# A change to a kernel

A Trainium2 kernel in raw Bass. Each change is traced through the code before it is run; then its result is given, and at the end why.

## The inputs

From the reference program:

~~~python
D_MODEL = 1024
BATCH = 1
SEQ = 512
DEPTH = 1
GLA_HEADS = 4
GLA_DK = 128
GLA_DV = 128
GLA_RANK = 16
GLA_TAU = 16.0
GLA_CHUNK = 64
CONV_CH = D_MODEL // 2
CONV_K = 3
SWA_Q_HEADS = 8
SWA_KV_HEADS = 2
SWA_HEAD_DIM = 64
SWA_WINDOW = 128
D_FF = 2816
FFN_CONV_K = 3
N_BRANCH = 3
EPS = 1e-6
MIX_SIZES = (
    GLA_HEADS * GLA_DK,
    GLA_HEADS * GLA_DK,
    GLA_HEADS * GLA_DV,
    GLA_HEADS * GLA_DV,
    GLA_RANK,
    CONV_CH,
    CONV_CH,
    CONV_CH,
    SWA_Q_HEADS * SWA_HEAD_DIM,
    SWA_KV_HEADS * SWA_HEAD_DIM,
    SWA_KV_HEADS * SWA_HEAD_DIM,
    N_BRANCH * D_MODEL,
)
D_IN_TOTAL = sum(MIX_SIZES)
DEPTH_2 = 2
ATTN_HEADS = 8
ATTN_HEAD_DIM = 64
ATTN_WIDTH = ATTN_HEADS * ATTN_HEAD_DIM
IDX_HEADS = 4
IDX_HEAD_DIM = 64
MAX_TOPK = 256
Q_BLOCK = 128
HGRN_HEADS = 4
HGRN_KEY_DIM = 128
HGRN_VAL_DIM = 128
HGRN_F_WIDTH = HGRN_HEADS * HGRN_KEY_DIM
HGRN_WIDTH = HGRN_HEADS * HGRN_VAL_DIM
HGRN_CHUNK = 64
D_FF_2 = -(-8 * D_MODEL // (3 * 256)) * 256
def setup_inputs(seed=0):
    out = dict(first_inputs(seed))
    for name, value in second_inputs(seed + 1).items():
        if name != "x":
            out[name + "_2"] = value
    return out
def setup_inputs(seed=0):
    import zlib
    import numpy as np
    out = dict(_drawn_inputs(seed))
    spreads = {}
    factors = {'gla_b_alpha': 8.0,
     'gla_norm_g': 7.172,
     'swa_sinks': 8.0,
     'g_ffn': 3.686,
     'norm_mix_2': 5.458,
     'norm_ffn_2': 4.767,
     'q_norm_2': 8.0,
     'k_norm_2': 8.0,
     'hgrn_norm_2': 8.0,
     'hgrn_lower_bound_2': 6.152}
    for name, (base, spread) in spreads.items():
        noise = np.random.default_rng([zlib.crc32(name.encode()), seed]).standard_normal(out[name].shape)
        drawn = base * np.exp(spread * noise) if base else spread * noise
        out[name] = __import__('jax').numpy.asarray(drawn.astype(out[name].dtype))
    for name, factor in factors.items():
        out[name] = (out[name] * factor).astype(out[name].dtype)
    return out
~~~

## The kernel

This version passes the check below. Parts that the changes do not touch are left out, as marked.

~~~python
from contextlib import ExitStack
import concourse.bass as bass
from concourse import mybir
import numpy as np
F32 = mybir.dt.float32
F32R = mybir.dt.float32r
I32 = mybir.dt.int32
U8 = mybir.dt.uint8
ALU = mybir.AluOpType
ACT = mybir.ActivationFunctionType
AX = mybir.AxisListType.X
P = 128
T = 512
NT = T // P
# ... lines 15 to 28 left out
AH = 8
HD = 64
LAYERS = 2
TOPK = 128
LEVELS = 7
NEG = -1.0e30
TAKEN = -3.0e38
# ... lines 36 to 55 left out
K_ID, K_BLK, K_ROT, K_CAUS, K_DIST, K_INV = 0, 128, 256, 384, 512, 768
N_CONST = 769
N_SUM = LEVELS + 2
class Semaphores:
    def __init__(self, sem):
# ... lines 61 to 76 left out
        self.pair_full = sem("pair_full")
        self.pair_free0 = sem("pair_free0")
# ... lines 79 to 115 left out
        self.g_split = sem("g_split")
        self.b_hi = sem("b_hi")
        self.branch_ready = sem("branch_ready")
        self.qk_done = sem("qk_done")
# ... lines 120 to 126 stand in the diff
        self.pv_read = sem("pv_read")
        self.r_root = sem("r_root")
        self.r_normed = sem("r_normed")
        self.rope_done = sem("rope_done")
# ... lines 131 to 144 left out
        self.dve_chain = sem("dve_chain")
# ... lines 146 to 199 left out
CORE_UNITS = NT * H // 2
SIDE_CORE_1 = 2 * 3 * 4 + 2 * 4 + 4 + 1
SIDE_CORE_2 = 4 * 6 + 4 + 4 + 2 * 4
MERGE_STEPS = 2 * (4 + 4 + 4)
SIDE_POST_1 = (4, 8)
SIDE_POST_2 = (4, 4)
# ... lines 206 to 212 stand in the diff
BARE_MIX_1, BARE_CONV, BARE_MIX_2, BARE_FFN = 2, 4, 4, 2
SHADOW = {(2, False): (2, 6), (4, False): (2, 2, 2, 2), (4, True): (0, 2, 3, 3)}
def core_steps(total, unit, slot):
    second = 2 if total >= 5 * CORE_UNITS else 1
    return (1, second, share(total - (3 + second) * CORE_UNITS, CORE_UNITS, unit), 1, 1)[slot]
def share(total, parts, i):
    return total * (i + 1) // parts - total * i // parts
def build_program(nc, a, out):
# ... lines 221 to 223 left out
    with ctx:
# ... lines 225 to 233 left out
        tmp = [sb(f"tmp{i}", [P, 2, T]) for i in range(4)]
# ... lines 235 to 247 left out
        sinks = sb("sinks", [P, AH])
        iw = sb("iw", [P, NT, 4])
        ident, blk, rot = const[:, K_ID:K_ID + P], const[:, K_BLK:K_BLK + P], const[:, K_ROT:K_ROT + P]
        causal = const[:, K_CAUS:K_CAUS + P]
        dist = const[:, K_DIST:K_DIST + 2 * P]
        psum = ctx.enter_context(nc.psum_tensor("psum", [P, 8, T], F32))
        pair = [psum[:, 0:2, :], psum[:, 2:4, :]]
        X = [psum[:, 4 + b, :] for b in range(4)]
        X4 = psum[:, 4:8, :]
        arena = (nc.sbuf_base + 31) // 32 * 32
        def at(name, kib, shape, dt=F32):
            return nc.alloc_sbuf_tensor_at(name, shape, dt, offset=arena + int(kib * 1024))
        wl = [nc.alloc_sbuf_tensor_at(f"wl{i}", [P, 2048], F32R, offset=ring + 8192 * i) for i in range(3)]
        brh = [at(f"brh{b}", k, [P, MC, T], F32R) for b, k in enumerate((0, 63, 16))]
        brl = [at(f"brl{b}", k + 8, [P, MC, T], F32R) for b, k in enumerate((0, 63, 16))]
# ... lines 263 to 265 left out
        gv = at("gv", 24, [P, NT, MIX])
# ... lines 267 to 278 left out
        sv = at("sv", 61, [P, NT, P])
        aq = at("aq", 49, [P, MC, T])
        ak = at("ak", 57, [P, MC, T])
        av = at("av", 65, [P, NT, MIX])
        iq = at("iq", 73, [P, 2, T])
        ik = at("ik", 77, [P, T])
        qk_pair = [aq[:, 0:2, :], aq[:, 2:4, :], ak[:, 0:2, :], ak[:, 2:4, :]]
        score1 = at("score1", 46, [P, 2 * P])
        score2 = at("score2", 40, [P, 3 * P])
# ... lines 288 to 300 stand in the diff
        fh = [at(f"fh{i}", 32 * i, [P, 8, T], F32R) for i in range(2)]
        fl = [at(f"fl{i}", 32 * i + 16, [P, 8, T], F32R) for i in range(2)]
        vh = at("vh", 32, [P, DC, T], F32R)
        vl = at("vl", 48, [P, DC, T], F32R)
        vl_first = at("vl_first", 16, [P, DC, T], F32R)
        root = at("root", 65, [P, T])
        scale = at("scale", 67, [P, T])
# ... lines 308 to 310 left out
        xtok = nc.alloc_sbuf_tensor_at("xtok", [P, NT, D], F32, offset=ul_at)
# ... lines 312 to 316 left out
        S = Semaphores(lambda name: ctx.enter_context(nc.semaphore(name)))
# ... lines 318 to 325 left out
            def up(self, sem, by=1):
                self.at[sem.name] = self.at.get(sem.name, 0) + by
                return self.at[sem.name]
        def take_on(side, steps):
            for _ in range(steps):
                next(side)
# ... lines 332 to 338 left out
        def _(pe):
            t = Turns()
            n = Place()
            mm = nc.tensor.matmul
# ... lines 343 to 351 left out
            def products(dst, terms, first, last):
                todo = [xy for h, l, r, q in terms for xy in ((h, r), (h, q), (l, r))]
                for i, (x, y) in enumerate(todo):
                    ins = mm(dst, x, y, start=first and i == 0, stop=last and i == len(todo) - 1)
# ... lines 356 to 486 left out
            def core_chunked(side, total):
                def turn_logs(u):
                    m, hp = u // 2, u % 2
                    for i in range(2):
                        ins = nc.tensor.transpose(X[0][:, i * P:(i + 1) * P], lg[:, 2 * hp + i, m * P:(m + 1) * P], ident)
# ... lines 492 to 495 left out
                for u in range(CORE_UNITS):
# ... lines 497 to 500 left out
                    for i in range(2):
                        mm(X[1 + i], lth[:, u % 2, i, :], csum[:], start=True, stop=False)
                        ins = mm(X[1 + i], ltl[:, u % 2, i, :], csum[:], start=False, stop=True)
# ... lines 504 to 508 left out
                    take_on(side, core_steps(total, u, 0) + core_steps(total, u, 1))
# ... lines 510 to 513 left out
                    for i in range(2):
                        ins = nc.tensor.transpose(X[0][:, i * P:(i + 1) * P], cdec[:, i, C_REST, :], ident)
                    ins.then_inc(S.kd_T, 1)
                    for c0, keys, queries in ((0, C_LEVEL, C_LEVEL), (2 * P, C_KEY, C_QUERY)):
                        pe.wait_ge(S.lev_ready, t.up(S.lev_ready))
                        for i in range(2):
                            ins = mm(X[3][:, c0 + i * P:c0 + (i + 1) * P], cdec[:, i, keys, :], cdec[:, i, queries, :],
                                     start=True, stop=True)
                    ins.then_inc(S.att_done, 1)
                    take_on(side, core_steps(total, u, 2) + core_steps(total, u, 3))
                    pe.wait_ge(S.pairs_done, t.up(S.pairs_done))
                    pe.wait_ge(S.kdt_done, t.up(S.kdt_done))
                    for i in range(2):
                        h = 2 * hp + i
                        ins = mm(X[0][:, i * P:(i + 1) * P], gv[:, m, h * P:(h + 1) * P], attT[:, i, :], start=True, stop=(m == 0))
                        if m > 0:
                            ins = mm(X[0][:, i * P:(i + 1) * P], state[:, h, :], cdec[:, i, C_CUM, :], start=False, stop=True)
                    ins.then_inc(S.out_done, 1)
                    for i in range(2):
                        h = 2 * hp + i
                        ins = mm(X[1][:, i * P:(i + 1) * P], kdt[:, i, :], gv[:, m, h * P:(h + 1) * P], start=True, stop=True)
                    ins.then_inc(S.kv_done, 1)
                    take_on(side, core_steps(total, u, 4))
# ... lines 537 to 539 left out
            def core_post(side, side_steps):
                for j in range(2):
                    finish(project(uh, ul))
                    pe.wait_ge(S.g_square, t.up(S.g_square))
                    for i in range(2):
                        ins = mm(X[i], ones[:], tmp[1][:, i, :], start=True, stop=True)
                    ins.then_inc(S.g_summed, 1)
# ... lines 547 to 590 stand in the diff
                    dst = new_pair()
                    for i in range(2):
                        half = slice(HD * i, HD * (i + 1))
                        ins = mm(dst[:, i, 0:(m + 1) * P], iq[half, j, m * P:(m + 1) * P], ik[half, 0:(m + 1) * P],
                                 start=True, stop=True)
                    ins.then_inc(S.pair_full, 1)
# ... lines 597 to 621 left out
            def side_core_1():
# ... lines 623 to 626 left out
                for m in range(NT):
                    ins = nc.tensor.transpose(dst[:, 0, m * P:(m + 1) * P], tmp[0][:, 0, m * P:(m + 1) * P], ident)
                ins.then_inc(S.pair_full, 1)
                yield
            def turn(src, ready=None):
# ... lines 632 to 636 left out
                for i in range(src.shape[1]):
                    ins = mm(dst[:, i, :], rot, src[:, i, :], start=True, stop=True)
                ins.then_inc(S.pair_full, 1)
            def side_core_2():
                for j in range(4):
# ... lines 642 to 648 left out
                    for i in range(2):
                        ins = mm(dst[:, i, :], blk, tmp[0][:, i, :], start=True, stop=True)
# ... lines 651 to 665 left out
                mm(dst[:, 0, :], rot, ik[:], start=True, stop=True).then_inc(S.pair_full, 1)
# ... lines 667 to 721 left out
            for i in range(2 * NT):
                m, half = i // 2, i % 2
# ... lines 724 to 729 left out
        def _(sp):
            sp.dma_start(const[:], a["c_const"]).then_inc(S.ident_in, 16)
            for p, (src, nk, width) in enumerate(panels):
# ... lines 733 to 735 left out
                if p == 0:
                    for half in range(2):
                        cols = slice(D // 2 * half, D // 2 * (half + 1))
                        sp.dma_start(xtok[:, :, cols], a["x"][0].rearrange("(n p) d -> p n d", p=P)[:, :, cols]).then_inc(x_in[half], 16)
# ... lines 740 to 745 left out
            sp.wait_ge(S.out_stored, 16 * NT)
# ... lines 747 to 756 left out
        def _(act):
# ... lines 758 to 760 left out
            def ahead(end=n_panels, done=0):
                while n.hi < end and (n.hi < 3 or panel_end[n.hi - 3] < n.q + done):
# ... lines 763 to 765 left out
                    nc.scalar.copy(wh[p % 3][:, 0:nk * width], raw[p % 3][:, 0:nk * width]).then_inc(S.hi_done, 1)
# ... lines 767 to 783 left out
            def passed(steps):
                yield from wait_steps(steps - 1)
# ... lines 786 to 795 left out
            def squares(g, first=False, final=None):
# ... lines 797 to 803 left out
                def high(s):
                    for c in (2 * s, 2 * s + 1):
                        fn(vh[:, c, :], xT[:, c, :], ACT.Copy, scale=g(c)).then_inc(S.v_hi, 1)
# ... lines 807 to 833 left out
            def roots(bare, final=False, turns=None):
                act.wait_ge(S.n_summed, t.up(S.n_summed))
                fn(root[:], X[0], ACT.Sqrt, bias=small[:, 0:1], scale=1.0 / D).then_inc(S.n_root, 1)
                if final:
                    act.wait_ge(S.n_ratio, t.up(S.n_ratio))
                    fn(root[:], scale[:], ACT.Sqrt, bias=small[:, 0:1], scale=1.0 / D).then_inc(S.n_root, 1)
                n.bare = bare
                return shadow(turns or SHADOW[bare, final])
            def shadow(turns):
                c = 0
                for turn in turns:
                    for _ in range(turn):
                        act.wait_ge(S.n_normed, t.up(S.n_normed))
                        nc.scalar.copy(uh[:, c, :], normed[:, c % 2, :]).then_inc(S.n_hi, 1)
                        c += 1
                    yield
            def soft(src, dst, b=None):
                if b is None:
                    fn(dst, src, ACT.Abs).then_inc(S.act_chain, 1)
                else:
                    fn(dst[:, 0, :], src[:, 0, :], ACT.Abs, bias=b[:, 0:1])
                    fn(dst[:, 1, :], src[:, 1, :], ACT.Abs, bias=b[:, 1:2]).then_inc(S.act_chain, 1)
                act.wait_ge(S.act_chain, t.up(S.act_chain))
                fn(dst, dst, ACT.Exp, scale=-1.0).then_inc(S.act_chain, 1)
                act.wait_ge(S.act_chain, t.up(S.act_chain))
                return fn(dst, dst, ACT.Ln, bias=1.0)
            def core(scale, side, total):
                def copy_logs(u):
                    act.wait_ge(S.lg_T, t.up(S.lg_T))
                    fn(lth[:, u % 2, :, :], X[0][:, 0:2 * P].rearrange("p (h f) -> p h f", h=2), ACT.Copy,
                       scale=scale).then_inc(S.lt_hi, 1)
                copy_logs(0)
                for u in range(CORE_UNITS):
                    for i in range(2):
# ... lines 868 to 870 left out
                        fn(dec[:, i, :, :].rearrange("p (b l) t -> p b (l t)", b=3), X4[:, 1:4, 0:3 * P],
                           ACT.Exp).then_inc(S.dec_done, 1)
# ... lines 873 to 876 left out
                    nc.scalar.copy(kdt[:], X[0][:, 0:2 * P].rearrange("p (h f) -> p h f", h=2)).then_inc(S.kdt_done, 1)
                    for slot in (2, 3, 4):
                        take_on(side, core_steps(total, u, slot))
                finish(side)
            def core_chunked(scale, side, total):
                def copy_logs(u):
                    act.wait_ge(S.lg_T, t.up(S.lg_T))
                    fn(lth[:, u % 2, :, :], X[0][:, 0:2 * P].rearrange("p (h f) -> p h f", h=2), ACT.Copy,
                       scale=scale).then_inc(S.lt_hi, 1)
                copy_logs(0)
                for u in range(CORE_UNITS):
                    act.wait_ge(S.sums_done, t.up(S.sums_done))
                    fn(cdec[:, :, 0:4, :].rearrange("p h l t -> p h (l t)"), X4[:, 1:3, :], ACT.Exp)
                    fn(cdec[:, :, C_KEY, :], X4[:, 1:3, C_QUERY * P:(C_QUERY + 1) * P], ACT.Exp,
                       scale=-1.0).then_inc(S.dec_done, 1)
                    if u + 1 < CORE_UNITS:
                        copy_logs(u + 1)
                    take_on(side, core_steps(total, u, 0) + core_steps(total, u, 1))
                    act.wait_ge(S.kd_T, t.up(S.kd_T))
                    nc.scalar.copy(kdt[:], X[0][:, 0:2 * P].rearrange("p (h f) -> p h f", h=2)).then_inc(S.kdt_done, 1)
                    for slot in (2, 3, 4):
                        take_on(side, core_steps(total, u, slot))
                finish(side)
            def mean_square(x, src, scale, signal):
                fn(x, src, ACT.Identity, bias=small[:, 0:1], scale=scale).then_inc(signal, 1)
# ... lines 902 to 904 left out
            def inverse_root(y):
                fn(y, y, ACT.Exp, scale=-0.5).then_inc(S.act_chain, 1)
                act.wait_ge(S.act_chain, t.up(S.act_chain))
                return fn(tmp[3][:], y, ACT.Square)
            def core_post(side, side_steps):
                act.wait_ge(S.out_read, t.up(S.out_read, CORE_UNITS))
                for j in range(2):
                    heads = slice(2 * j, 2 * j + 2)
# ... lines 913 to 925 left out
                    nc.scalar.copy(brh[0][:, heads, :], tmp[3][:]).then_inc(S.b_hi, 1)
                    take_on(side, side_steps[j])
            def indexed(m):
                for j in range(2):
                    kk = (m + 1) * P
                    src = next_pair()
                    act.wait_ge(S.pair_full, n.q)
                    if j > 0:
                        act.wait_ge(S.i_scored, t.up(S.i_scored))
# ... lines 935 to 963 stand in the diff
                    nc.scalar.copy(brh[2][:, 2 * j:2 * j + 2, :], src[:, 2 * j:2 * j + 2, :]).then_inc(S.b_hi, 1)
            def halve(s):
                act.wait_ge(S.y_added, t.up(S.y_added))
                fn(uh[:, 2 * s:2 * s + 2, :], merged[:, 2 * s:2 * s + 2, :], ACT.Copy, scale=0.5).then_inc(S.m_hi, 1)
            def merge(gates, last=False):
                for j in range(2):
                    for i in range(2):
# ... lines 971 to 975 left out
                        fn(gates[i][:], src, ACT.Tanh, scale=0.5).then_inc(pair_free[(n.q - 1) % 2], 1)
# ... lines 977 to 989 left out
            def ffn(conv, opened, g=None, final=None):
                for step, third in FFN_STEPS:
# ... lines 992 to 999 left out
                    for i in range(i0, i0 + THIRDS[third]):
                        if conv:
                            for part in range(2):
# ... lines 1003 to 1005 left out
                                for c in range(2):
                                    ch = part * FC + 2 * i + c
                                    ins = fn(tmp[part][:, c, :], src[:, c, :], ACT.Copy, scale=fconv[:, 2, ch:ch + 1])
# ... lines 1009 to 1027 left out
                        nc.scalar.copy(fh[third % 2][:, c:c + 2, :], tmp[2][:]).then_inc(S.f_hi, 1)
            def side_core_1():
                for j in range(2):
# ... lines 1031 to 1034 left out
                    nc.scalar.copy(brh[1][:, 2 * j:2 * j + 2, :], tmp[3][:]).then_inc(S.b_hi, 1)
# ... lines 1036 to 1145 left out
            for l in range(LAYERS):
                opened = roots(BARE_MIX_2, l == 0)
                for j in range(2):
# ... lines 1149 to 1154 left out
                    if l == 0:
                        fn(ta[:], src, ACT.Abs).then_inc(S.act_chain, 1)
                        fn(gk[:, 2 * j:2 * j + 2, :], src, ACT.Sigmoid, scale=-1.0).then_inc(pair_free[(n.q - 1) % 2], 1)
                        act.wait_ge(S.act_chain, t.up(S.act_chain))
                        ahead(done=1)
                    else:
                        fn(ta[:], src, ACT.Sigmoid)
                        fn(tb[:], src, ACT.Sigmoid, scale=-1.0).then_inc(pair_free[(n.q - 1) % 2], 1)
# ... lines 1163 to 1170 left out
                if l == 0:
                    for j in range(2):
                        fn(tmp[2 * j][:], tmp[2 * j][:], ACT.Exp, scale=-1.0).then_inc(S.act_chain, 1)
                    for j in range(2):
                        act.wait_ge(S.act_chain, t.up(S.act_chain))
                        fn(tmp[2 * j][:], tmp[2 * j][:], ACT.Ln, bias=1.0).then_inc(S.soft_done, 1)
# ... lines 1177 to 1190 left out
        def _(dve):
# ... lines 1192 to 1200 left out
            def passed(steps):
                yield from wait_steps(steps - 1)
# ... lines 1203 to 1207 left out
            def gather(s, final=False):
                dve.wait_ge(S.n_square, t.up(S.n_square))
                for b in range(2 if final else 1):
                    a = tmp[s % 2 + 2 * b]
                    signal = S.dve_chain if final and b == 0 else S.n_part
                    if s == 0:
                        v.tensor_tensor(sqsum[:, b, :], a[:, 0, :], a[:, 1, :], ALU.add).then_inc(signal, 1)
                    else:
                        v.tensor_tensor(sqsum[:, b, :], sqsum[:, b, :], a[:, 0, :], ALU.add).then_inc(S.dve_chain, 1)
                        dve.wait_ge(S.dve_chain, t.up(S.dve_chain))
                        v.tensor_tensor(sqsum[:, b, :], sqsum[:, b, :], a[:, 1, :], ALU.add).then_inc(signal, 1)
# ... lines 1219 to 1226 left out
            def full(clipped=None):
                dve.wait_ge(S.pair_full, n.q)
                if n.bare:
# ... lines 1230 to 1232 left out
                    v.tensor_tensor(src, src, scale[:].unsqueeze(1).to_broadcast([P, 2, T]), ALU.mult).then_inc(signal, 1)
# ... lines 1234 to 1237 left out
            def roots(g, bare, final=False):
                dve.wait_ge(S.n_root, t.up(S.n_root))
                first = scale1 if final else scale
                v.reciprocal(first[:], root[:]).then_inc(S.dve_chain, 1)
                dve.wait_ge(S.dve_chain, t.up(S.dve_chain))
                if final:
                    v.tensor_tensor(scale[:], X[1], scale1[:], ALU.mult).then_inc(S.dve_chain, 1)
                    dve.wait_ge(S.dve_chain, t.up(S.dve_chain))
                    v.tensor_tensor(scale[:], scale[:], scale1[:], ALU.mult).then_inc(S.n_ratio, 1)
                    dve.wait_ge(S.n_ratio, t.up(S.n_ratio))
                    dve.wait_ge(S.n_root, t.up(S.n_root))
                    v.reciprocal(root[:], root[:]).then_inc(S.dve_chain, 1)
                    dve.wait_ge(S.dve_chain, t.up(S.dve_chain))
                    v.tensor_tensor(scale[:], root[:], scale1[:], ALU.mult).then_inc(S.dve_chain, 1)
# ... lines 1252 to 1254 left out
            def shadow(g, turns):
                def scaled(c):
# ... lines 1257 to 1269 left out
            def core(scale, side, total):
# ... lines 1271 to 1278 left out
                for u in range(CORE_UNITS):
# ... lines 1280 to 1298 left out
                    for l in range(LEVELS + 1):
# ... lines 1300 to 1303 left out
                        mask = pairmask[:, l, :].unsqueeze(1).to_broadcast([P, 2, P])
                        src = X[1 + l // 2 % 3][:, 2 * P * (l % 2):2 * P * (l % 2 + 1)].rearrange("p (h t) -> p h t", h=2)
                        signal = S.pairs_done if l % 2 else S.dve_chain
                        v.copy_predicated(attT[:], mask, src).then_inc(signal, 1)
# ... lines 1308 to 1324 left out
            def core_chunked(scale, side, total):
# ... lines 1326 to 1333 left out
                for u in range(CORE_UNITS):
# ... lines 1335 to 1342 left out
                    def scaled(slot, x):
                        return v.tensor_tensor(cdec[:, :, slot, :], cdec[:, :, slot, :], x[:, heads, tok], ALU.mult)
                    scaled(C_REST, gk).then_inc(S.kd_ready, 1)
                    half = lambda x, part: x[:, :, part * (P // 2):(part + 1) * (P // 2)]
                    e = cdec[:, :, C_LEVEL, :]
                    v.tensor_tensor(half(e, 1), half(e, 1), half(gq[:, heads, tok], 1), ALU.mult)
                    v.tensor_tensor(half(e, 0), half(e, 0), half(gk[:, heads, tok], 0), ALU.mult).then_inc(S.lev_ready, 1)
                    scaled(C_QUERY, gq)
                    scaled(C_KEY, gk).then_inc(S.lev_ready, 1)
                    scaled(C_CUM, gq)
                    take_on(side, core_steps(total, u, 1))
                    dve.wait_ge(S.att_done, t.up(S.att_done))
                    for c0, allowed, signal in ((0, pairmask[:, 0, :], S.dve_chain), (2 * P, chunkmask[:], S.pairs_done)):
                        mask = allowed.unsqueeze(1).to_broadcast([P, 2, P])
                        src = X[3][:, c0:c0 + 2 * P].rearrange("p (h t) -> p h t", h=2)
                        v.copy_predicated(attT[:], mask, src).then_inc(signal, 1)
                        dve.wait_ge(signal, t.up(signal))
                    take_on(side, core_steps(total, u, 2) + core_steps(total, u, 3))
# ... lines 1361 to 1366 left out
                    else:
                        for i in range(2):
                            h = 2 * hp + i
                            ins = v.scalar_tensor_tensor(state[:, h, :], state[:, h, :], decay[:, i:i + 1], kv[:, i, :],
                                                         ALU.mult, ALU.add)
                        ins.then_inc(S.state_done, 1)
                    dve.wait_ge(S.state_done, t.up(S.state_done))
                    take_on(side, core_steps(total, u, 4))
# ... lines 1375 to 1380 left out
            def core_post(g, same, side, side_steps, selection=None):
                for j in range(2):
                    if selection:
                        take_on(selection, SELECT_EARLY)
# ... lines 1385 to 1393 left out
                    v.tensor_tensor(tmp[3][:], tmp[3][:], tmp[0][:], ALU.mult).then_inc(S.g_prod, 1)
                    dve.wait_ge(S.g_prod, t.up(S.g_prod))
                    dve.wait_ge(S.b_hi, t.up(S.b_hi))
                    low(brl[0][:, 2 * j:2 * j + 2, :], tmp[3][:], brh[0][:, 2 * j:2 * j + 2, :],
# ... lines 1398 to 1454 stand in the diff
                    low(brl[2][:, 2 * j:2 * j + 2, :], dst[:, 2 * j:2 * j + 2, :], brh[2][:, 2 * j:2 * j + 2, :],
                        S.branch_ready if j else S.dve_chain)
            def halve(s):
                dve.wait_ge(S.m_hi, t.up(S.m_hi))
                v.scalar_tensor_tensor(ul[:, 2 * s:2 * s + 2, :], merged[:, 2 * s:2 * s + 2, :], 0.5,
                                       uh[:, 2 * s:2 * s + 2, :].bitcast(F32), ALU.mult, ALU.subtract).then_inc(S.m_lo, 1)
            def merge(gates, first=False, last=False):
                for j in range(2):
# ... lines 1463 to 1469 left out
                    for s in range(2):
# ... lines 1471 to 1475 left out
                        v.scalar_tensor_tensor(dst, gates[s][:], 1.0, src, ALU.add, ALU.mult).then_inc(pair_free[(n.q - 1) % 2], 1)
                        dve.wait_ge(pair_free[(n.q - 1) % 2], (n.q - 1) // 2 + 1)
                        if not first:
                            signal = S.y_added if last else S.dve_chain
                            v.tensor_tensor(acc, acc, tmp[3][:], ALU.add).then_inc(signal, 1)
# ... lines 1481 to 1487 left out
            def residual(g=None, final=False):
                for s in range(DC // 2):
# ... lines 1490 to 1492 left out
                    if g and s == DC // 2 - 1:
                        v.tensor_tensor(x[:, 0, :], x[:, 0, :], src[:, 0, :], ALU.add).then_inc(S.half_added, 1)
                        dve.wait_ge(S.half_added, t.up(S.half_added))
                        x, src = x[:, 1, :], src[:, 1, :]
                    v.tensor_tensor(x, x, src, ALU.add).then_inc(pair_free[(n.q - 1) % 2], 1)
# ... lines 1498 to 1502 left out
            def taps(y, x, w, ch):
                v.scalar_tensor_tensor(y[:, 1:T], x[:, 0:T - 1], w(1, ch), y[:, 1:T], ALU.mult, ALU.add).then_inc(S.dve_chain, 1)
                dve.wait_ge(S.dve_chain, t.up(S.dve_chain))
                return v.scalar_tensor_tensor(y[:, 2:T], x[:, 0:T - 2], w(0, ch), y[:, 2:T], ALU.mult, ALU.add)
# ... lines 1507 to 1544 left out
            def cosine(x):
                k = x.shape[1]
                v.tensor_tensor(tmp[2][:, 0:k, :], x, cosT[:].unsqueeze(1).to_broadcast([P, k, T]), ALU.mult).then_inc(S.dve_chain, 1)
                dve.wait_ge(S.dve_chain, t.up(S.dve_chain))
            def turned(dst):
# ... lines 1550 to 1555 left out
                v.tensor_tensor(dst, tmp[2][:, 0:k, :], tmp[3][:, 0:k, :], ALU.add).then_inc(S.rope_done, 1)
                dve.wait_ge(S.rope_done, t.up(S.rope_done))
            def selected(m):
                return (bias1[:], bias2[:], bias3[:])[m - 1]
            def score_keys(m):
                sc = scores[m - 1]
                for j in range(2):
                    next_pair()
                    dve.wait_ge(pair_free[(n.q - 1) % 2], (n.q - 1) // 2 + 1)
                    for i in range(2):
# ... lines 1566 to 1569 left out
                        else:
                            v.scalar_tensor_tensor(sc, r, wt, sc, ALU.mult, ALU.add).then_inc(signal, 1)
                        dve.wait_ge(signal, t.up(signal))
                own = sc[:, m * P:]
                v.tensor_tensor(own, own, causal, ALU.add).then_inc(S.dve_chain, 1)
                dve.wait_ge(S.dve_chain, t.up(S.dve_chain))
            def select(m):
                sc = scores[m - 1]
                for r in range(TOPK // 8):
                    v.max(top8[:], sc).then_inc(S.dve_chain, 1)
                    dve.wait_ge(S.dve_chain, t.up(S.dve_chain))
                    v.match_replace(sc, top8[:], sc, TAKEN).then_inc(S.dve_chain, 1)
                    dve.wait_ge(S.dve_chain, t.up(S.dve_chain))
                    if r == TOPK // 8 - 1:
                        v.tensor_scalar(selected(m), sc, TAKEN / 3, -NEG, ALU.is_gt, ALU.mult).then_inc(S.dve_chain, 1)
# ... lines 1585 to 1589 left out
            def side_core_1():
# ... lines 1591 to 1627 left out
                v.tensor_copy(sk[HD:P, 1, :], src[HD:P, 0, :]).then_inc(pair_free[(n.q - 1) % 2], 1)
                yield
                yield from passed(1)
            def side_core_2(l):
# ... lines 1632 to 1662 left out
                v.tensor_copy(ik[0:HD, :], src[0:HD, 0, :])
                v.tensor_copy(ik[HD:P, :], src[0:HD, 0, :])
                v.tensor_copy(iwT, src[HD:HD + 4, 0, :]).then_inc(pair_free[(n.q - 1) % 2], 1)
# ... lines 1666 to 1668 left out
                cosine(ik[:].unsqueeze(1))
# ... lines 1670 to 1673 left out
                v.tensor_scalar(iw[:].rearrange("p m h -> p (m h)"), src[:, 1, 0:4 * NT], 1.0 / 16, None, ALU.mult)
                v.tensor_tensor(tmp[3][:, 0, :], src[:, 0, :], sinT[:], ALU.mult).then_inc(pair_free[(n.q - 1) % 2], 1)
                dve.wait_ge(pair_free[(n.q - 1) % 2], (n.q - 1) // 2 + 1)
                v.tensor_tensor(ik[:], tmp[2][:, 0, :], tmp[3][:, 0, :], ALU.add).then_inc(S.rope_done, 1)
# ... lines 1678 to 1690 left out
            copy_x(1)
            dve.wait_ge(S.vec_T, t.up(S.vec_T))
            v.tensor_copy(fconv[:].rearrange("p k c -> p (k c)"), pair[0][:, 1, 0:6 * FC]).then_inc(S.dve_chain, 1)
            dve.wait_ge(S.dve_chain, t.up(S.dve_chain))
# ... lines 1695 to 1700 stand in the diff
            gains = lambda v0: (lambda c: vec[:, v0 + c:v0 + c + 1])
            for s in range(DC // 2):
                if s > 1:
                    copy_x(s)
# ... lines 1705 to 1709 left out
            for j in range(2):
# ... lines 1711 to 1713 left out
                v.tensor_tensor(gk[:, 2 * j:2 * j + 2, :], src, scale[:].unsqueeze(1).to_broadcast([P, 2, T]),
# ... lines 1715 to 1737 left out
            for l in range(LAYERS):
                v.tensor_scalar(small[:, 9 + l:10 + l], vech[:, V_QN + l:V_QN + l + 1], -HD ** -0.5, None, ALU.mult).then_inc(S.dve_chain, 1)
# ... lines 1740 to 1745 left out
            v.tensor_scalar(turns, angle, 1.0 / (2 * np.pi), MAGIC, ALU.mult, ALU.add).then_inc(S.dve_chain, 1)
# ... lines 1747 to 1749 left out
            for part in TWO_PI:
                v.scalar_tensor_tensor(angle, turns, -part, angle, ALU.mult, ALU.add).then_inc(S.dve_chain, 1)
# ... lines 1752 to 1756 left out
            v.scalar_tensor_tensor(turns, angle, float(np.pi / 2), turns, ALU.add, ALU.add).then_inc(S.dve_chain, 1)
# ... lines 1758 to 1763 left out
            for j in range(2):
                dve.wait_ge(S.soft_done, t.up(S.soft_done))
                for i in range(2):
                    c = 2 * j + i
                    v.tensor_scalar(tmp[2 * j + 1][:, i, :], X[c], vec[:, V_GLAB + c:V_GLAB + c + 1], 0.0,
                                           ALU.add, ALU.min).then_inc(S.dve_chain, 1)
# ... lines 1770 to 1783 left out
            for l in range(LAYERS):
                opened = roots(gain_first if l == 0 else gains(V_NMIX + DC * l), BARE_MIX_2, l == 0)
                for j in range(2):
# ... lines 1787 to 1791 left out
                    else:
                        full()
                        dve.wait_ge(pair_free[(n.q - 1) % 2], (n.q - 1) // 2 + 1)
                        for i in range(2):
# ... lines 1796 to 1798 left out
                            v.tensor_scalar(ta[:, i, :], ta[:, i, :], span, lo, ALU.mult, ALU.add).then_inc(signal, 1)
# ... lines 1800 to 1822 left out
                v.tensor_scalar(hidden[:], causal, -1.0, None, ALU.mult).then_inc(S.dve_chain, 1)
# ... lines 1824 to 1826 left out
                selection = select_all()
# ... lines 1828 to 1832 left out
            for i in range(2 * NT):
                m, half = i // 2, i % 2
                dve.wait_ge(S.y_T, t.up(S.y_T))
                v.tensor_copy(xtok[:, m, MIX * half:MIX * (half + 1)], X[i % 4]).then_inc(S.y_out, 1)
# ... lines 1837 to 1841 left out
def shape_constants():
# ... lines 1843 to 1847 left out
    half = HD // 2
# ... lines 1849 to 1889 left out
~~~

## The check

Each version is built for the chip and then run in the instruction-level simulator with its race detector on. The run must end, and the outputs must be finite and agree with the reference within bounds. A version can fail by a data race, a semaphore race, a deadlock, NaN or inf, wrong values, a read of memory that it has not written, or a refusal by the build. The simulator fills memory that was never written with NaN and refuses most reads of bytes that still belong to an earlier tile. The race detector takes semaphore waits and drains, with what follows from them, as order. Queue order serves between TensorE's matmuls and transposes, except in the row-tile case below; on another engine it does not order a compute instruction's write after an earlier compute instruction's read, whatever the distance. It also counts as data races, when nothing orders them, two engines on one PSUM bank and 32-partition quadrant, reads included; two matmuls from different row tiles of one tiling mode into one bank and quadrant; and two Pool instructions in which different Q7 cores both read or both write the same 16 partitions, the cores being counted from each operand's start partition. A wait on an engine's compute instruction covers its earlier compute instructions. Most reads of SBUF or PSUM bytes last written under another tensor's name are refused, padding included.

## Change 1, to the kernel above

~~~diff
--- before.py
+++ after.py
@@ -120,7 +120,7 @@
         self.logit_done = sem("logit_done")
         self.negmax = sem("negmax")
         self.prob_done = sem("prob_done")
-        self.scaled = sem("scaled")
+        self.inverted = sem("inverted")
         self.pt_done = sem("pt_done")
         self.pt_read = sem("pt_read")
         self.pv_done = sem("pv_done")
@@ -206,7 +206,8 @@
 SIDE_WINDOW = [8, 9, 9, 10]
 SIDE_SPARSE = [4] * NT
 SELECT_EARLY = 14
-SELECT_LATE = ((NT - 1) * TOPK // 8 - 2 * SELECT_EARLY, (NT - 1) * AH)
+HEAD_PAIRS = [(m, p) for m in range(NT) for p in range(AH // 2)]
+SELECT_LATE = ((NT - 1) * TOPK // 8 - 2 * SELECT_EARLY, (NT - 1) * AH // 2 - 1)
 assert sum(SIDE_POST_1) + sum(SIDE_WINDOW) == 2 * MERGE_STEPS and sum(SIDE_POST_2) + sum(SIDE_SPARSE) == MERGE_STEPS
 SLOPES = [2.0 ** -(h + 1) for h in range(AH)]
 LOW_PIECE = 512
@@ -288,13 +289,14 @@
         score3 = at("score3", 16, [P, 4 * P])
         scores = [score1[:], score2[:], score3[:]]
         hidden = at("hidden", 48, [P, P])
+        wide = at("inverse", 47, [P, 2, P])
         bias1 = at("bias1", 44, [P, 2 * P])
         bias2 = at("bias2", 42, [P, 3 * P])
         bias3 = at("bias3", 20, [P, 4 * P])
         iwT = tmp[0][HD:HD + 4, 0, :]
-        logit = [tmp[0][:, i, :] for i in range(2)]
-        prob = [tmp[1][:, i, :] for i in range(2)]
-        probT = [tmp[2][:, i, :] for i in range(2)]
+        prob = [tmp[0], tmp[1]]
+        probT = tmp[2]
+        inverse = [wide[:, i, :] for i in range(2)]
         merged = at("merged", 32, [P, DC, T])
         early = [at(f"early{i}", 24 + 4 * i, [P, 2, T]) for i in range(2)]
         late = [tmp[0], tmp[1]]
@@ -547,44 +549,51 @@
                     take_on(side, side_steps[j])
                 pe.wait_ge(S.g_root, t.up(S.g_root, 2))
             def attention(q, kof, vof, blocks, side, side_steps, indexed=False):
-                steps = [(m, h) for m in range(NT) for h in range(AH)]
                 def qk(i):
-                    m, h = steps[i]
-                    half = slice(HD * (h % 2), HD * (h % 2 + 1))
-                    if i >= 2:
+                    m, p = HEAD_PAIRS[i]
+                    if i >= 1:
                         pe.wait_ge(S.logit_done, t.up(S.logit_done))
                     b0, b1 = blocks(m)
-                    mm(X[i % 2][:, 0:(b1 - b0) * P], q[half, h // 2, m * P:(m + 1) * P], kof(h)[:, b0 * P:b1 * P],
-                       start=True, stop=True).then_inc(S.qk_done, 1)
+                    for e in range(2):
+                        ins = mm(X[e][:, 0:(b1 - b0) * P], q[HD * e:HD * (e + 1), p, m * P:(m + 1) * P],
+                                 kof(2 * p + e)[:, b0 * P:b1 * P], start=True, stop=True)
+                    ins.then_inc(S.qk_done, 1)
+                def turn_probs(i, e):
+                    b0, b1 = blocks(HEAD_PAIRS[i][0])
+                    if e or i > 0:
+                        pe.wait_ge(S.pt_read, t.up(S.pt_read))
+                    for b in range(b1 - b0):
+                        ins = nc.tensor.transpose(X[2][:, b * P:(b + 1) * P], prob[i % 2][:, e, b * P:(b + 1) * P], ident)
+                    ins.then_inc(S.pt_done, 1)
                 def pv(i):
-                    m, h = steps[i]
+                    m, p = HEAD_PAIRS[i]
                     b0, b1 = blocks(m)
-                    if h % 2 == 0 and i >= 2:
+                    if i > 0:
                         pe.wait_ge(S.pv_read, t.up(S.pv_read))
+                    pe.wait_ge(S.inverted, t.up(S.inverted))
+                    nc.tensor.transpose(X[3][:, P:2 * P], inverse[i % 2], ident)
                     for b in range(b0, b1):
-                        ins = mm(X[3][HD * (h % 2):HD * (h % 2 + 1), 0:P], vof(h, b), probT[i % 2][:, (b - b0) * P:(b - b0 + 1) * P],
-                                 start=(b == b0), stop=(b == b1 - 1))
+                        for e in range(2):
+                            ins = mm(X[3][HD * e:HD * (e + 1), 0:P], vof(2 * p + e, b),
+                                     probT[:, e, (b - b0) * P:(b - b0 + 1) * P], start=(b == b0), stop=(b == b1 - 1))
                     ins.then_inc(S.pv_done, 1)
                 qk(0)
-                for i, (m, h) in enumerate(steps):
-                    if indexed and i == 0:
-                        index(NT - 1)
-                    if i + 1 < len(steps):
-                        qk(i + 1)
-                    take_on(side, share(side_steps[m], AH, h))
-                    if i > 0:
-                        pe.wait_ge(S.pt_read, t.up(S.pt_read))
-                    pe.wait_ge(S.scaled, t.up(S.scaled))
-                    b0, b1 = blocks(m)
-                    for b in range(b1 - b0):
-                        ins = nc.tensor.transpose(X[2][:, b * P:(b + 1) * P], prob[i % 2][:, b * P:(b + 1) * P], ident)
-                    ins.then_inc(S.pt_done, 1)
+                qk(1)
+                if indexed:
+                    index(NT - 1)
+                for i, (m, p) in enumerate(HEAD_PAIRS):
+                    pe.wait_ge(S.prob_done, t.up(S.prob_done))
+                    turn_probs(i, 0)
                     if i > 0:
                         pv(i - 1)
+                    take_on(side, share(side_steps[m], AH // 2, p))
+                    turn_probs(i, 1)
+                    if i + 2 < len(HEAD_PAIRS):
+                        qk(i + 2)
                 pe.wait_ge(S.pt_read, t.up(S.pt_read))
-                pv(len(steps) - 1)
+                pv(len(HEAD_PAIRS) - 1)
                 pe.wait_ge(S.pv_read, t.up(S.pv_read))
-                pe.wait_ge(S.logit_done, t.up(S.logit_done, 2))
+                pe.wait_ge(S.logit_done, t.up(S.logit_done))
                 finish(side)
             def index(m):
                 for j in range(2):
@@ -935,29 +944,37 @@
                     fn(tmp[3][:, :, 0:kk], src[:, :, 0:kk], ACT.Relu).then_inc(pair_free[(n.q - 1) % 2], 1)
                 act.wait_ge(S.i_scored, t.up(S.i_scored))
             def attention(blocks, sink, side, side_steps):
-                steps = [(m, h) for m in range(NT) for h in range(AH)]
                 def exps(i):
-                    m, h = steps[i]
+                    m, p = HEAD_PAIRS[i]
                     kk = (blocks(m)[1] - blocks(m)[0]) * P
                     st = stat[:, 8 * (i % 2):8 * (i % 2) + 8]
                     act.wait_ge(S.logit_done, t.up(S.logit_done))
                     if sink:
                         act.wait_ge(S.negmax, t.up(S.negmax))
-                    if sink:
-                        fn(st[:, 3:4], sinks[:, h:h + 1], ACT.Exp, bias=st[:, 1:2])
-                    fn(prob[i % 2][:, 0:kk], logit[i % 2][:, 0:kk], ACT.Exp, bias=st[:, 1:2], scale=1.0 if sink else -1.0,
-                       accum_out=st[:, 2:3]).then_inc(S.prob_done, 1)
+                    for e in range(2):
+                        h = 2 * p + e
+                        if sink:
+                            fn(st[:, 6 + e:7 + e], sinks[:, h:h + 1], ACT.Exp, bias=st[:, 2 + e:3 + e], scale=-1.0)
+                        ins = fn(prob[i % 2][:, e, 0:kk], prob[i % 2][:, e, 0:kk], ACT.Exp, bias=st[:, 2 + e:3 + e],
+                                 scale=1.0 if sink else -1.0, accum_out=st[:, 4 + e:5 + e])
+                    ins.then_inc(S.prob_done, 1)
+                def copy_turned(i, e):
+                    kk = (blocks(HEAD_PAIRS[i][0])[1] - blocks(HEAD_PAIRS[i][0])[0]) * P
+                    act.wait_ge(S.pt_done, t.up(S.pt_done))
+                    if e == 0 and i > 0:
+                        act.wait_ge(S.pv_done, t.up(S.pv_done))
+                    nc.scalar.copy(probT[:, e, 0:kk], X[2][:, 0:kk]).then_inc(S.pt_read, 1)
                 exps(0)
-                for i, (m, h) in enumerate(steps):
-                    if not sink and i == 0:
-                        indexed(NT - 1)
-                    if i + 1 < len(steps):
+                if not sink:
+                    indexed(NT - 1)
+                for i, (m, p) in enumerate(HEAD_PAIRS):
+                    if i + 1 < len(HEAD_PAIRS):
                         exps(i + 1)
-                    take_on(side, share(side_steps[m], AH, h))
-                    kk = (blocks(m)[1] - blocks(m)[0]) * P
-                    act.wait_ge(S.pt_done, t.up(S.pt_done))
-                    nc.scalar.copy(probT[i % 2][:, 0:kk], X[2][:, 0:kk]).then_inc(S.pt_read, 1)
-                act.wait_ge(S.pv_read, t.up(S.pv_read, len(steps) // 2))
+                    copy_turned(i, 0)
+                    take_on(side, share(side_steps[m], AH // 2, p))
+                    copy_turned(i, 1)
+                t.up(S.pv_done)
+                act.wait_ge(S.pv_read, t.up(S.pv_read, len(HEAD_PAIRS)))
                 src = sq if sink else aq
                 finish(side)
                 for j in range(2):
@@ -1398,57 +1415,64 @@
                         S.branch_ready if j else S.g_split)
                     take_on(side, side_steps[j])
             def attention(blocks, sink, side, side_steps, selection=None):
-                steps = [(m, h) for m in range(NT) for h in range(AH)]
                 dst = sq if sink else aq
                 def front(i):
-                    m, h = steps[i]
+                    m, p = HEAD_PAIRS[i]
                     kk = (blocks(m)[1] - blocks(m)[0]) * P
                     st = stat[:, 8 * (i % 2):8 * (i % 2) + 8]
+                    logit = prob[i % 2]
+                    if i >= 2:
+                        dve.wait_ge(S.pt_done, t.up(S.pt_done, 2))
                     dve.wait_ge(S.qk_done, t.up(S.qk_done))
+                    for e in range(2):
+                        h = 2 * p + e
+                        if sink:
+                            ins = v.scalar_tensor_tensor(logit[:, e, 0:kk], dist[:, 2 * P - kk:2 * P], -SLOPES[h],
+                                                         X[e][:, 0:kk], ALU.mult, ALU.add)
+                        else:
+                            mask = hidden[:] if m == 0 else selected(m)
+                            ins = v.tensor_tensor_reduce(out=logit[:, e, 0:kk], in0=X[e][:, 0:kk], in1=mask, scale=1.0,
+                                                         scalar=-TAKEN, op0=ALU.add, op1=ALU.min,
+                                                         accum_out=st[:, 2 + e:3 + e])
+                    ins.then_inc(S.logit_done, 1)
                     if sink:
-                        v.scalar_tensor_tensor(logit[i % 2][:, 0:kk], dist[:, 2 * P - kk:2 * P], -SLOPES[h],
-                                                      X[i % 2][:, 0:kk], ALU.mult, ALU.add).then_inc(S.logit_done, 1)
                         dve.wait_ge(S.logit_done, t.up(S.logit_done))
-                        v.tensor_reduce(st[:, 0:1], logit[i % 2][:, 0:kk], AX, ALU.max).then_inc(S.dve_chain, 1)
+                        v.tensor_reduce(st[:, 0:2], logit[:, :, 0:kk], AX, ALU.max).then_inc(S.dve_chain, 1)
                         dve.wait_ge(S.dve_chain, t.up(S.dve_chain))
-                        v.tensor_scalar(st[:, 1:2], st[:, 0:1], sinks[:, h:h + 1], -1.0, ALU.max, ALU.mult).then_inc(S.negmax, 1)
+                        v.scalar_tensor_tensor(st[:, 2:4], st[:, 0:2], -1.0, sinks[:, 2 * p:2 * p + 2],
+                                               ALU.mult, ALU.min).then_inc(S.negmax, 1)
                     else:
-                        mask = hidden[:] if m == 0 else selected(m)
-                        v.tensor_tensor_reduce(out=logit[i % 2][:, 0:kk], in0=X[i % 2][:, 0:kk], in1=mask, scale=1.0,
-                                                      scalar=-TAKEN, op0=ALU.add, op1=ALU.min, accum_out=st[:, 1:2]).then_inc(S.logit_done, 1)
                         t.up(S.logit_done)
                 def back(i):
-                    m, h = steps[i]
-                    kk = (blocks(m)[1] - blocks(m)[0]) * P
                     st = stat[:, 8 * (i % 2):8 * (i % 2) + 8]
                     dve.wait_ge(S.prob_done, t.up(S.prob_done))
                     if sink:
-                        v.tensor_tensor(st[:, 2:3], st[:, 2:3], st[:, 3:4], ALU.add).then_inc(S.dve_chain, 1)
+                        v.tensor_tensor(st[:, 4:6], st[:, 4:6], st[:, 6:8], ALU.add).then_inc(S.dve_chain, 1)
                         dve.wait_ge(S.dve_chain, t.up(S.dve_chain))
-                    v.reciprocal(st[:, 4:5], st[:, 2:3]).then_inc(S.dve_chain, 1)
+                    v.reciprocal(inverse[i % 2].rearrange("p (e d) -> p e d", e=2), st[:, 4:6].unsqueeze(2).to_broadcast([P, 2, HD])).then_inc(S.inverted, 1)
+                    dve.wait_ge(S.inverted, t.up(S.inverted))
+                def out(i):
+                    m, p = HEAD_PAIRS[i]
+                    dve.wait_ge(S.pv_done, t.up(S.pv_done))
+                    o = dst[:, p, m * P:(m + 1) * P]
+                    v.tensor_copy(o, X[3][:, 0:P]).then_inc(S.dve_chain, 1)
                     dve.wait_ge(S.dve_chain, t.up(S.dve_chain))
-                    v.tensor_scalar(prob[i % 2][:, 0:kk], prob[i % 2][:, 0:kk], st[:, 4:5], None, ALU.mult).then_inc(S.scaled, 1)
-                    dve.wait_ge(S.scaled, t.up(S.scaled))
-                def out(i):
-                    m, h = steps[i]
-                    dve.wait_ge(S.pv_done, t.up(S.pv_done, 2))
-                    v.tensor_copy(dst[:, h // 2, m * P:(m + 1) * P], X[3][:, 0:P]).then_inc(S.pv_read, 1)
+                    v.tensor_tensor(o, o, X[3][:, P:2 * P], ALU.mult).then_inc(S.pv_read, 1)
                 front(0)
-                for i, (m, h) in enumerate(steps):
+                front(1)
+                for i, (m, p) in enumerate(HEAD_PAIRS):
                     back(i)
-                    rounds = share(*SELECT_LATE, i) if selection and m + 1 < NT else 0
-                    if h == AH - 1:
-                        take_on(selection, rounds)
-                    if i + 1 < len(steps):
-                        front(i + 1)
-                    if i % 2 == 1 and i > 1:
-                        out(i - 2)
+                    if i > 0:
+                        out(i - 1)
                     if selection and i == 0:
                         score_keys(NT - 1)
-                    if h < AH - 1:
-                        take_on(selection, rounds)
-                    take_on(side, share(side_steps[m], AH, h))
-                out(len(steps) - 1)
+                    if selection and i < SELECT_LATE[1]:
+                        take_on(selection, share(*SELECT_LATE, i))
+                    take_on(side, share(side_steps[m], AH // 2, p))
+                    if i + 2 < len(HEAD_PAIRS):
+                        front(i + 2)
+                t.up(S.pt_done, 4)
+                out(len(HEAD_PAIRS) - 1)
                 finish(side)
                 for j in range(2):
                     dve.wait_ge(S.b_hi, t.up(S.b_hi))
@@ -1695,6 +1719,8 @@
             v.tensor_copy(vec[:], pair[0][:, 0, 0:N_VEC]).then_inc(S.vec_ready, 1)
             dve.wait_ge(S.vec_ready, t.up(S.vec_ready))
             v.tensor_scalar(vech[:], vec[:], -0.5, None, ALU.mult).then_inc(S.dve_chain, 1)
+            dve.wait_ge(S.dve_chain, t.up(S.dve_chain))
+            v.tensor_scalar(sinks[:], sinks[:], -1.0, None, ALU.mult).then_inc(S.dve_chain, 1)
             dve.wait_ge(S.dve_chain, t.up(S.dve_chain))
             v.tensor_tensor(small[:, 32:40], vec[:, V_GFIN:V_GFIN + DC], vec[:, V_NMIX:V_NMIX + DC], ALU.mult).then_inc(S.dve_chain, 1)
             dve.wait_ge(S.dve_chain, t.up(S.dve_chain))
~~~

### Trace

1. The hunks in order.
- Semaphores: `scaled` becomes `inverted`.
- Constants: `HEAD_PAIRS` holds 16 (m, p) pairs; `SELECT_LATE` becomes (20, 11).
- Layout: `wide = at("inverse", 47, [P, 2, P])`; `prob` becomes whole `tmp[0]`, `tmp[1]`; `probT` becomes `tmp[2]`; `logit` goes.
- PE: `qk` writes X[0] and X[1] for one pair; `turn_probs` uses X[2]; `pv` uses X[3] columns 0:128, and a transpose of `inverse` uses columns 128:256.
- ACT: two exponentials per pair, in place, and two `copy_turned` calls.
- DVE: `front`, `back`, `out` work per pair; normalisation moves to `out`.
- Setup: `sinks` is negated once.

2. Counts over one attention, 16 pairs.
- `qk_done`: 16 increments, 16 DVE waits.
- `logit_done`: 16 increments; PE waits 15 times in `qk` and once at the end; ACT waits 16 times; DVE counts 16.
- `pt_done`: 32 increments; ACT waits 32 times; DVE counts 14*2 + 4 = 32.
- `pt_read`: 32 increments; PE waits 1 + 30 + 1 = 32 times.
- `pv_done`: 16; ACT counts 15 plus `t.up(S.pv_done)`. `pv_read`: 16; PE waits 15 + 1 times.
- `inverted`: 16 on PE and DVE. `prob_done`: 16 on both.
All totals agree.

3. Could the start deadlock in the indexed case? PE issues qk(0), and qk(1) waits for logit_done 1, which front(0) gives. PE then runs index(3). ACT runs exps(0), then `indexed(3)`, which needs `i_scored` from DVE. DVE runs front(0), front(1) and back(0), whose prob_done 1 comes from exps(0), already ahead of `indexed`. Then `score_keys(3)` runs. No cycle. Middle trip i=6: PE waits prob_done 7 from ACT's exps(6), issued in ACT trip 5 after front(6) of DVE trip 4. Last trip i=15: no further `qk` or `front`; `pv(15)` follows pt_read 32.

4. Slot reuse. Does front(i) overwrite `prob[i % 2]` before PE has read pair i-2? front(2) waits pt_done 2, both turns of pair 0; closed. `probT`: copy_turned(1,0) waits pv_done 1, so pv(0) has read it; PE reaches pv(0) after turn_probs(1,0), which waits pt_read 2, so both halves are filled. `stat` columns 4:8 are rewritten by exps(i+2) after front(i+2), which follows the waited back(i). `inverse[i % 2]` is rewritten in back(i), after out(i-2) saw pv_done i-1, whose increment follows the transpose.

5. PSUM. `qk` runs in row tiles 0:64 and 64:128, into different banks. In `pv`, e=0 writes quadrants 0 and 1, and e=1 quadrants 2 and 3. The Trainium skill's PSUM page has `first_mm` clear bits per bank and written quadrant, not data, so the interleaved groups stay apart and the transposed inverse in columns 128:256 survives. DVE's two reads of X[3] follow pv_done, and the next `pv` waits `pv_read`. `v.tensor_tensor(o, o, X[3][:, P:2 * P], ...)` has one PSUM input, which is legal.

6. Values. inverse[q, 64e+d] holds 1/sum_e[q]; its transpose is [64e+d, q], matching X[3] rows. Sinks: `(st*-1) min (-sink)` is -max(max, sink), and the sink exponential with `scale=-1.0` restores +sink. The maths is right. The load of `sinks` and its wait are in left-out lines, so the added negation cannot be judged there.

7. Selection: 28 rounds early, then 20 over i=0..10, cumulative 1, 3, 5, 7, 9, 10, 12, 14, 16, 18, 20. Round 32 is passed at i=2, before front(8) at i=6. Round 48 is reached at i=10, before front(12). `score_keys(3)` runs at i=0, before selection 3 starts. Closed.

8. Who else owns arena bytes 47 to 48 KiB? `wide` is 2*128*4 = 1024 bytes. `score1` covers 46..47, `hidden` 48..48.5, `bias1` 44..45: no overlap. `merged = at("merged", 32, [P, DC, T])`: `vh` at 32 and `vl` at 48 have the same shape, and D=1024 gives DC=8, so it takes 8*512*4 = 16 KiB, 32..48. Chunk 7 is 46..48, and its columns 256:512 are exactly `inverse`.

9. Is `merged` live during attention? The assert puts `SIDE_POST_1` (12) plus `SIDE_WINDOW` (36) at 2*MERGE_STEPS = 48, so two merges run beside the window branch. MERGE_STEPS 24 is two halves of 12; a half handles two pairs of chunks, and the last pair of the first merge is chunks 6 and 7, which `halve` later reads as `merged[:, 6:8, :]`. The index expression of `acc` is left out, but eight chunks through two `j` and two `s` leave chunk 7 in the set.

10. Run it. Post steps: 12. m=0 adds 8, giving 20. m=1 shares 9 as 2, 2, 2, 3, so the first merge reaches step 24 at about i=5. On DVE, trip 5 does back(5), writing inverse[1] at 47.5..48; out(4); then the side, writing merged chunk 7 over the same bytes. PE reads inverse[1] in pv(5), in its trip 6. Its waits are prob_done 7 (behind front(6), DVE trip 4), pt_read, pv_read 5 (out(4)) and inverted 6 (back(5)). The DVE ones all precede the side's write; ACT's visible waits before pt_read name nothing after it. So DVE's write and PE's read are unordered. A shift of the yields by a trip does not help: the side always sits between back(i) and the PE read in pv(i).

11. Does anything survive later? back(6) and back(7) rewrite 47..48 under the name `inverse`; the second merge then does `v.tensor_tensor(acc, acc, tmp[3][:], ALU.add)` on chunk 7, reading bytes last written as `inverse`. That is a foreign read, later in time. In the sparse attention, step 24 falls at i=15, again between back(15) and pv(15): the same conflict. `score1`, `bias1` and `bias2` share `merged` too, but their last uses end before chunks 4 to 7 are stored.

12. Weighing: handshakes, banks and arithmetic close; the placement of `inverse` inside `merged` does not. The unordered pair in window attention is met first; the foreign read of chunk 7 follows. The forecast is a data race, with a refused read as the near alternative.

Verdict before the run: it fails with a data race (chance of passing: 8 in 100).

### Result

The version failed with a data race.

~~~text
RaceCondition: Single-core race (core 0)
READ(inverse_84) without proper synchronization with prior op WRITE(merged_88) which is DVE instruction #269, but this READ is only synchronized with DVE instructions through #268.
Prior Instruction I-16910 : DVE TensorScalarPtr wait:S[pair_full]>=27 out=[dt.float32@merged_88_set+3072:[[4096, 128], [1, 1024]]] in=[dt.float32@early1_90_set:[[1024, 128], [1, 1024]], 1, dt.float32@psum_set:[[4096, 128], [1, 1024]]] op0=AluOpType.add reverse0=False op1=AluOpType.mult reverse1=False apply_transpose=False is_tensor_scalar_addr=False is_scalar_tensor_tensor=True is_tensor_tensor_scan=False negate_second_output=False  update:S[pair_free0]++1
Current Instruction I-1764 :  PE Matmult wait:S[inverted]>=6 out=[dt.float32@psum_set+3712:[[4096, 128], [1, 128]]] in=[dt.float32@const_set:[[769, 128], [1, 128]], dt.float32@inverse_84_set+128:[[256, 128], [1, 128]]] start_tensor_calc=True stop_tensor_calc=True is_transpose=True tile_size=(128, 128) tile_position=(0, 0) 
~~~

## Trying a fix

Steps 8 to 10 found this fault. DVE instruction #269 writes merged_88 from element 3072, chunks 6 and 7, over inverse_84, while the PE Matmult (transpose) reads inverse_84+128, inverse[1], after waiting only for `inverted` >= 6, hence DVE through #268. `wide` needs bytes outside `merged`, in both attentions.

~~~diff
--- before.py
+++ after.py
@@ -290,5 +290,5 @@
         scores = [score1[:], score2[:], score3[:]]
         hidden = at("hidden", 48, [P, P])
-        wide = at("inverse", 47, [P, 2, P])
+        wide = at("inverse", 22, [P, 2, P])
         bias1 = at("bias1", 44, [P, 2 * P])
         bias2 = at("bias2", 42, [P, 3 * P])
~~~

At 22..23 KiB `wide` clears `merged`, `early`, `score3` and `bias3` (20..22). It lies in `brh[2]`, which ACT first writes after `pv_read` 16, behind every PE read of the inverse. back(0) waits for `prob_done`, so earlier ACT tenants of those bytes are ordered, and PE ones through `qk_done`. The risk is a left-out arena tensor still live at 22 KiB, or a second fault behind the first; likely neither, since `brh[2]` must own that room anyway. Chance of passing: 84 in 100.

The patched version passed the check.

The run confirms that 22 to 23 KiB serves as the place of `inverse`; the patched version was not run on a chip. It is a cure: the bytes leave `merged`, no wait is added, and both slots and the change's order stay. It gives up nothing printed. One point of the try needs correcting: `inverted` >= 6 reaches DVE only through the reciprocal of back(5), and the two instructions of out(4) come after it. PE also waits for `pv_read` 5 in pv(5), so #268 is the multiply of out(4), and the write #269 follows it. That no arena tensor in a left-out line is live there was a guess, which the pass bears out. Bytes 18 to 19 KiB, between `score3` and `bias3`, look equally free but were not run.

## Why change 1 failed

The rule, from the check, is that a read on one engine must be ordered against a write of the same bytes on another, under whatever name each uses them. Before the change no such read existed: the reciprocal stayed in `stat`, and DVE scaled `prob` itself before PE saw it.

A chip would be harmed: the bytes are physically shared, a late transpose reads merge data, and back(6) and back(7) overwrite part of the stored accumulator (not run).

The trace in hindsight. The forecast was right. Step 8 found the overlap and step 10 decided it: the side steps reach 12 + 8 + 2 + 2 = 24 at i=5, in agreement with the message. The handshake totals in step 2 recount correctly. Step 9 rested on the left-out index of `acc`; the message settles that chunks 6 and 7 are stored in one write. Step 11's claim that the last uses of `score1`, `bias1` and `bias2` end before chunks 4 to 7 are stored rests on left-out lines; the pass is in line with it. Its foreign read and sparse conflict are not run; the patched version has neither through `inverse`, which lies outside `merged`.

To carry over. When a change places a new buffer at a fixed offset, list every buffer covering those bytes, including side work interleaved with its lifetime, and check that the buffer's last reader on another engine is ordered before their writes, and that no write of the new buffer falls on data that another still has to read.
